# A change to a kernel

A Trainium2 kernel in raw Bass. Each change is traced through the code before it is run; then its result is given, and at the end why.

## The inputs

From the reference program:

~~~python
D_MODEL = 1024
BATCH = 1
SEQ = 128
DEPTH = 2
DEC_BATCH = 1
DEC_SEQ = 512
PAST_LEN = 128
GRID_W = 64
N_BRANCH = 3
BRANCH_W = D_MODEL // 2
HY_ORDER = 2
HY_WIDTH = BRANCH_W
HY_POS_BANDS = 16
HY_POS_DIM = 1 + 2 * HY_POS_BANDS
HY_FILT_HIDDEN = 64
HY_DECAY_TARGET = 1e-2
HY_FAST_DECAY = 0.3
HY_SLOW_DECAY = 1.5
NA_HEADS = 8
NA_HEAD_DIM = BRANCH_W // NA_HEADS
NA_WIN_ROWS = 8
NA_WIN_COLS = 16
DA_HEADS = 8
DA_HEAD_DIM = BRANCH_W // (2 * DA_HEADS)
DA_V_DIM = 2 * DA_HEAD_DIM
D_FF = -(-(8 * D_MODEL) // (3 * 256)) * 256
IN_W = 3 * HY_WIDTH + 3 * BRANCH_W + 3 * BRANCH_W + N_BRANCH * D_MODEL
ROPE_BASE = 10000.0
EPS = 1e-6
Q_BLOCK = 128
NEG_INF = -1e30
kernel_name = 'hybrid_diffusion_trunk_step'
~~~

The reference program's inputs, by name, type and shape:

~~~text
x_prompt: float32 [1, 128, 1024]
x_sample: float32 [1, 512, 1024]
cache_na_k: float32 [1, 2, 128, 8, 64]
cache_na_v: float32 [1, 2, 128, 8, 64]
cache_da_k: float32 [1, 2, 128, 8, 64]
cache_da_v: float32 [1, 2, 128, 8, 64]
c: float32 [1, 1024]
c_ctx: float32 [1024]
w_ada: float32 [2, 1024, 6144]
b_ada: float32 [2, 6144]
norm_mix: float32 [2, 1024]
norm_ffn: float32 [2, 1024]
w_in: float32 [2, 1024, 7680]
hy_conv_w: float32 [2, 3, 1536]
hy_conv_b: float32 [2, 1536]
hy_filt_w1: float32 [2, 33, 64]
hy_filt_b1: float32 [2, 64]
hy_filt_w2: float32 [2, 64, 64]
hy_filt_b2: float32 [2, 64]
hy_filt_w3: float32 [2, 64, 2048]
hy_filt_freq: float32 [2, 64]
hy_bias: float32 [2, 2, 512]
na_rpb: float32 [2, 8, 15, 31]
da_lambda: float32 [2, 4, 32]
da_subln: float32 [2, 64]
w_lift: float32 [2, 3, 512, 1024]
w_out: float32 [2, 1024, 1024]
w_ffn_in: float32 [2, 1024, 5632]
w_ffn_out: float32 [2, 2816, 1024]
norm_final: float32 [1024]
~~~

## The kernel

This version passes the check below. Parts that the changes do not touch are left out, as marked.

~~~python
import math
from contextlib import ExitStack
import numpy as np
import concourse.bass as bass
from concourse import mybir
F32 = mybir.dt.float32
F32R = mybir.dt.float32r
BF16 = mybir.dt.bfloat16
ALU = mybir.AluOpType
ACT = mybir.ActivationFunctionType
AX = mybir.AxisListType.X
DEPTH = 2
D = 1024
KD = D // 128
C = 128
L = 512
T = C + L
HALF = T // 2
NT = T // 128
BW = 512
KB = BW // 128
HEADS = 8
GW = 64
ROWS = L // GW
BLK = 16
DFF = 2816
KF = DFF // 128
KFH = KF // 2
FEAT = 33
HID = 64
EPS = 1e-6
NEG = -1e30
DA_SCALE = 32 ** -0.5
TW = T + 2
LAT0 = C + 1
N_UHY, N_NA, N_DA, N_MERGE, N_OUT = 12, 12, 12, 36, 8
N_FIN, N_FOUT = 2 * KFH, KFH
S_UHY = 0
S_NA = S_UHY + N_UHY
S_DA = S_NA + N_NA
S_MERGE = S_DA + N_DA
S_OUT = S_MERGE + N_MERGE
S_FFN = S_OUT + N_OUT
STRIPS = S_FFN + 2 * (N_FIN + N_FOUT)
N_ADA = 6 * KD
N_ADA1 = 2 * KD
ADA_SLOTS = 3
NA_BLOCKS = [[0, 1], [0, 1, 2], [1, 2, 3], [2, 3]]
NA_BIAS0 = [2, 1, 1, 0]
DA_SPANS = [((512, 640), (896, 1024)), ((0, 640), (896, 1536))]
MASK0 = [0, 2, 5, 8]
P_BADA, P_NMIX, P_NFFN, P_CW, P_CB, P_HB, P_END = 0, 48, 56, 64, 100, 112, 120
R_SUB, R_LAM, R_LI, R_END = 0, 64, 192, 194
W_LA, W_LB, W_CA, W_CB, W_EPS, W_M0, W_H0, W_END = 0, 1, 2, 3, 4, 5, 9, 11
def build(nc, a):
    ctx = ExitStack()
    with ctx:
        def sem(name):
            return ctx.enter_context(nc.semaphore(name))
        top = [-(-nc.sbuf_base // 32) * 32]
        def keep(name, shape, dt):
            size = int(np.prod(shape[1:])) * (2 if dt == BF16 else 4)
            t = nc.alloc_sbuf_tensor_at(name, list(shape), dt, offset=top[0])
            top[0] += -(-size // 32) * 32
            return t
        x = keep("x", [128, KD, T], F32)
        wraw = [keep(f"wraw{i}", [128, KD, 128], F32) for i in range(2)]
# ... lines 68 to 84 left out
        linv = keep("linv", [128, 16], F32)
        mods = keep("mods", [128, DEPTH, 2 * N_ADA1], F32)
        linvs = keep("linvs", [128, DEPTH, 16], F32)
        mx = keep("mx", [128, 4], F32)
# ... lines 89 to 96 left out
        def at(name, kib, shape, dt=F32):
            size = int(np.prod(shape[1:])) * (2 if dt == BF16 else 4)
            off = base + int(round(kib * 1024))
            assert off % 4 == 0 and off + size <= nc.sbuf_usable_end, (name, off + size)
            return nc.alloc_sbuf_tensor_at(name, list(shape), dt, offset=off)
        hhi = at("hhi", 0, [128, KD, T], F32R)
        hlo = at("hlo", 20, [128, KD, T], F32R)
        xin = at("xin", 0, [128, NT, D])
        hfull = at("hfull", 0, [128, NT, 4, BW])
        habs = at("habs", 40, [128, 2, 4, BW])
        heo = at("heo", 56, [128, NT, 2, BW])
        ctab = at("ctab", 76, [128, 4, L])
        stab = at("stab", 84, [128, 4, L])
# ... lines 110 to 112 left out
        csinv = at("csinv", 101, [128, C])
        decay = at("decay", 101.5, [128, NT, BW])
        hst = [at(f"hst{i}", 111.5 + 6 * i, [128, 3, BW]) for i in range(2)]
        feats = at("feats", 123.5, [FEAT, T])
        farg = at("farg", 126, [128, T])
        fk = at("fk", 128.5, [HID, T])
        habst = at("habst", 128.5, [128, BW])
        fw3 = at("fw3", 131, [128, 4, BW])
        fw1 = at("fw1", 139, [FEAT, HID])
        fw2 = at("fw2", 139.25, [HID, HID])
# ... lines 123 to 129 left out
        yhy_lo = at("yhy_lo", 40, [128, KB, T], F32R)
        zt = at("zt", 101.5, [128, NT, BW])
        yhy_hi = at("yhy_hi", 101.5, [128, KB, T], F32R)
        rawu = [at(f"rawu{i}", 111.5 + 2.625 * i, [128, TW + 2]) for i in range(2)]
        yr = [at(f"yr{i}", 116.75 + 4 * i, [128, 2, BW]) for i in range(2)]
        yt = at("yt", 124.75, [128, 4, BW])
        hld = [at(f"hld{i}", 132.75 + 6 * i, [128, 3, BW]) for i in range(2)]
        ztmp = [at(f"ztmp{i}", 144.75 + 2.625 * i, [128, TW]) for i in range(2)]
        naq = at("naq", 50.5, [128, KB, T])
        nak = at("nak", 60.5, [128, KB, T])
        yna_hi = at("yna_hi", 50.5, [128, KB, T], F32R)
        yna_lo = at("yna_lo", 60.5, [128, KB, T], F32R)
        nav = at("nav", 71, [128, NT, BW])
        nao = at("nao", 81, [128, NT, BW])
        nckt = at("nckt", 91, [128, BW])
        ncv = at("ncv", 93, [128, BW])
        nckT = at("nckT", 95, [128, KB, 128])
        nqz = [at(f"nqz{i}", 97 + i, [128, 2, 128]) for i in range(2)]
        bexp = at("bexp", 111.5, [128, HEADS, 5, 128])
        NRPB = 7 * 31 + 48
        rpbr = at("rpbr", 131.5, [128, HEADS, NRPB])
        nap = [at(f"nap{i}", 140 + 2 * i, [128, 512]) for i in range(2)]
        napt = [at(f"napt{i}", 144 + 2 * i, [128, 4, 128]) for i in range(2)]
        nkout = at("nkout", 148, [128, BW])
        nada = [at(f"nada{i}", 131.5 + 4 * i, [128, KD, 128]) for i in range(2)]
        daq = at("daq", 71, [128, KB, T])
        dak = at("dak", 81, [128, KB, T])
        yda_hi = at("yda_hi", 71, [128, KB, T], F32R)
        yda_lo = at("yda_lo", 81, [128, KB, T], F32R)
        dav = at("dav", 91, [128, NT, BW])
        dao = at("dao", 111.5, [128, NT, BW])
        dckt = at("dckt", 121.5, [128, BW])
        dcv = at("dcv", 123.5, [128, BW])
        dckT = at("dckT", 125.5, [128, KB, 128])
        dqz = [at(f"dqz{i}", 127.5 + 2 * i, [128, 4, 128]) for i in range(2)]
        dp1 = [at(f"dp1{i}", 133.5 + 5 * i, [128, 640]) for i in range(2)]
        dp2 = [at(f"dp2{i}", 136 + 5 * i, [128, 640]) for i in range(2)]
        dpt = [at(f"dpt{i}", 143.5 + 2.5 * i, [128, 5, 128]) for i in range(2)]
        dsw = at("dsw", 143.5, [128, L])
        draw = [at(f"draw{i}", 133.5 + 2.5 * i, [128, T]) for i in range(2)]
        dkout = at("dkout", 148.5, [128, BW])
        dosq = at("dosq", 125.5, [128, NT, BW])
        mghi = at("mghi", 111.5, [128, KD, T], F32R)
        mglo = at("mglo", 131.5, [128, KD, T], F32R)
# ... lines 174 to 181 left out
        PS = ctx.enter_context(nc.psum_tensor("PS", [128, 8, 512], F32))
        PSF = PS[:, :, :].rearrange("p b n -> p (b n)")
        spectra = nc.dram_tensor("spectra", [DEPTH, 2, NT, 128, 3, BW], F32, kind="Internal").ap()
        def pair(p):
            return PS[:, 2 * p:2 * p + 2, 0:HALF]
        def halves(ap):
            return ap.rearrange("p (h n) -> p h n", h=2)
        s_const = sem("consts_in")
        w_in = [sem(f"strip_in{i}") for i in range(2)]
# ... lines 191 to 209 left out
        s_hmm = sem("filter_sum")
        s_hev = sem("filter_kept")
        s_l1in = sem("filter_abs")
        s_l1 = sem("filter_l1")
        s_heo = sem("filter_even_odd")
        s_sp = sem("spectrum_sum")
        s_spev = sem("spectrum_kept")
        s_spout = [sem(f"spectrum_out{i}") for i in range(2)]
        s_mods = sem("mods_kept")
        s_layer_end = sem("layer_end")
        s_par = sem("params_in")
        s_tab = sem("tables_in")
        nada_in = [sem(f"late_ada_in{i}") for i in range(2)]
        nada_used = sem("late_ada_used")
        s_modr = sem("mod_ready")
        s_sq = sem("squares")
        s_ss = sem("square_sums")
        s_rt = sem("root")
        s_rs = sem("rstd_ready")
        s_t = sem("normed")
        s_hi = sem("h_hi")
        s_h = sem("h_ready")
        s_u = sem("uhy_sum")
        s_uraw = sem("uhy_raw")
        s_uconv = sem("uhy_conv")
# ... lines 235 to 270 left out
        s_dce = sem("da_turn_kept")
        s_dqz = sem("da_queries")
        s_lamv = sem("lambda_dots")
        s_lame = sem("lambda_exp")
        s_ds = sem("da_scores")
        s_dm = sem("da_max")
        s_dp = sem("da_probs")
        s_da = sem("da_diff")
        s_dt = sem("da_diff_turned")
        s_dpt = sem("da_pt_ready")
        s_dpv = sem("da_pv")
        s_do = sem("da_out_kept")
        s_dss = sem("da_square_sums")
# ... lines 284 to 309 left out
        layer_sems = range(s_layer_end.num, s_last.num + 1)
        def end_filters(eng, lay, clears=False):
            eng.drain().then_inc(s_filter_end, 1)
            if clears:
                eng.wait_ge(s_filter_end, 3)
                eng.sem_clear(filter_sems)
                eng.sem_inc(s_fcleared, 1)
            eng.wait_ge(s_fcleared, lay + 1)
        def end_layer(eng, lay, clears=False):
            eng.drain().then_inc(s_layer_end, 1)
            if clears:
                eng.wait_ge(s_layer_end, 3)
                eng.sem_clear(layer_sems)
                eng.sem_inc(s_cleared, 1)
            eng.wait_ge(s_cleared, lay + 1)
        block = ctx.enter_context(nc.Block())
        def grid(ap):
            return ap.rearrange("p (r b c) -> p b r c", r=ROWS, b=4)
        def rows_of(ap):
            return ap.rearrange("p (r c) -> p r c", c=BLK)
        def blocks_of(ap):
            return ap.rearrange("p (b r c) -> p b r c", b=4, c=BLK)
        @block.sync
        def _(sp):
# ... lines 334 to 342 left out
            with sp.Fori(0, DEPTH) as lay:
                for m in range(N_ADA1):
# ... lines 345 to 347 left out
                    sp.dma_start(ada[j][:, :, :].rearrange("p k n -> p (k n)"),
                                 a["w_ada"][lay, m]).then_inc(ada_in[j], 16)
                sp.wait_ge(s_fcleared, lay + 1)
                sp.sem_inc(s_sp_turn, 1)
# ... lines 352 to 359 left out
        def _(pool):
            pool.sem_inc(w_split, 2)
            with pool.Fori(0, DEPTH * STRIPS // 2) as i:
                for j in range(2):
                    pool.wait_ge(w_in[j], 16 * (i + 1))
                    pool.wait_ge(w_used, 2 * i + j + 2)
                    pool.sem_inc(s_turn, 1)
                    raw, hi, lo = (w[j][:, :, :].rearrange("p k n -> p (k n)") for w in (wraw, whi, wlo))
                    nc.gpsimd.tensor_scalar(hi, raw, 1.0, None, ALU.mult)
                    pool.drain()
                    nc.gpsimd.tensor_tensor(lo, raw, hi, ALU.subtract).then_inc(w_split, 1)
        @block.tensor
        def _(pe):
            pe.sem_inc(w_used, 2)
            def tiles_of(lay, idx, slot, work):
                pe.wait_ge(w_split, lay * STRIPS + idx + 3)
                for t, (kt, hi, lo, p, start, stop, done) in enumerate(work):
                    out = pair(p)
                    for m, (w, mv) in enumerate(((whi, hi), (whi, lo), (wlo, hi))):
                        for h in range(2):
                            ins = pe.matmul(out[:, h, :], w[slot][:, kt, :], mv[:, h * HALF:(h + 1) * HALF],
                                            start=start and m == 0, stop=stop and m == 2)
                            if t == m == h == 0:
                                ins.then_inc(w_used, 1)
                    if done is not None:
                        ins.then_inc(done, 1)
            def h_work(p, done):
                return [(k, hhi[:, k, :], hlo[:, k, :], p, k == 0, k == KD - 1,
                         done if k == KD - 1 else None) for k in range(KD)]
# ... lines 389 to 403 left out
            def norm_sums(waits):
                for k in range(KD):
                    pe.wait_ge(s_sq, waits + k + 1)
                    for h in range(2):
                        ins = pe.matmul(PS[:, h, 0:HALF], ones[:, :], sq[k % 2][:, h * HALF:(h + 1) * HALF],
                                        start=(k == 0), stop=(k == KD - 1))
                    ins.then_inc(s_ss, 1)
# ... lines 411 to 421 left out
            pe.wait_ge(s_table, 16 * 6)
            def ada_strip(lhs, ready, m, used):
                pe.wait_ge(*ready)
                for k in range(KD):
                    ins = pe.matmul(PS[:, 7, 2 * m:2 * m + 2], lhs[:, k, :], cs[:, k, :],
                                    start=(k == 0), stop=(k == KD - 1))
                ins.then_inc(used, 1)
            with pe.Fori(0, DEPTH) as lay:
                ada_n = [0]
                def ada_strips(n):
                    for _ in range(n):
                        m = ada_n[0]
                        if m == N_ADA1:
                            return
                        ada_n[0] += 1
                        j = m % ADA_SLOTS
                        ada_strip(ada[j], (ada_in[j], 16 * (m // ADA_SLOTS + 1)), m, ada_used)
# ... lines 439 to 451 left out
                for n in range(4 * NT):
# ... lines 453 to 455 left out
                    pe.matmul(PS[:, n % 4, :], farg[:, i * 128:(i + 1) * 128], fw3[:, q, :],
                              start=True, stop=True).then_inc(s_hmm, 1)
                    if n % 4 == 3:
                        ada_strips(1)
# ... lines 460 to 488 left out
            with pe.Fori(0, DEPTH) as lay:
# ... lines 490 to 501 left out
                for o in range(2):
# ... lines 503 to 517 left out
                    def forward(s, fc):
                        if s >= 2:
                            pe.wait_ge(s_y, 5 * o + s - 1)
                        for part, (lt, ct) in enumerate(((ctab, cctab), (stab, cstab))):
                            out = PS[:, 2 * (s % 2) + part, :]
                            if fc == 0:
                                ins = pe.matmul(out, ct[:, :], zt[:, 0, :], start=True, stop=True)
                            else:
                                for r in range(4):
                                    ins = pe.matmul(out, lt[:, r, (fc - 1) * 128:fc * 128], zt[:, 1 + r, :],
                                                    start=(r == 0), stop=(r == 3))
                        ins.then_inc(s_z, 1)
                    def inverse(s, fc):
                        pe.wait_ge(s_y, 5 * o + s + 1)
                        for c in range(KB):
                            for part, (lt, ct) in enumerate(((ctab, cctab), (sinv, csinv))):
# ... lines 534 to 537 left out
                                else:
                                    ins = pe.matmul(PS[:, 4 + c, :], w, lt[:, fc - 1, :],
                                                    start=(fc == 1 and part == 0), stop=(fc == 4 and part == 1))
                            if fc == 4:
                                ins.then_inc(s_inv, 1)
                        if fc == 0:
                            ins.then_inc(s_inv, 1)
                    for s, fc in enumerate(FC_ORDER):
                        forward(s, fc)
                        if s >= 1:
# ... lines 548 to 564 left out
                def na_scores(n):
                    qb, h = n // HEADS, n % HEADS
                    if n >= 2:
                        pe.wait_ge(s_np, n - 1)
                    pe.wait_ge(s_nqz, n // 2 + 1)
                    ch = h // 2
                    out = PS[:, n % 2, :]
                    q = nqz[n // 2 % 2][:, h % 2, :]
                    if qb == 0:
                        pe.matmul(out[:, 0:128], q, nak[:, ch, 0:C], start=True, stop=True).then_inc(s_ns, 1)
                        return
                    j = qb - 1
                    b0, nb = NA_BLOCKS[j][0], len(NA_BLOCKS[j])
                    lat0, cache0 = (128, 0) if j == 3 else (0, nb * 128)
                    lat = out[:, lat0:lat0 + nb * 128]
                    pe.matmul(lat, q, nak[:, ch, C + b0 * 128:C + (b0 + nb) * 128],
                              start=True, stop=False)
                    pe.matmul(lat, identb[:, :], maskb[:, MASK0[j]:MASK0[j] + nb, :], start=False, stop=True)
                    pe.matmul(out[:, cache0:cache0 + 128], q, nckT[:, ch, :],
                              start=True, stop=True).then_inc(s_ns, 1)
                def na_turn(n):
                    qb = n // HEADS
                    nk = 1 if qb == 0 else len(NA_BLOCKS[qb - 1]) + 1
                    pe.wait_ge(s_np, n + 1)
                    if n >= 2:
                        pe.wait_ge(s_npt, n - 1)
                    for i in range(nk):
                        ins = pe.transpose(PS[:, 2 + n % 2, i * 128:(i + 1) * 128],
                                           nap[n % 2][:, i * 128:(i + 1) * 128], ident[:, :])
                    ins.then_inc(s_nt, 1)
                def na_pv(n):
                    qb, h = n // HEADS, n % HEADS
                    pe.wait_ge(s_npt, n + 1)
                    if h == 0 and qb >= 2:
                        pe.wait_ge(s_no, qb - 1)
                    hc = slice(h * 64, (h + 1) * 64)
                    if qb == 0:
                        vs = [nav[:, 0, hc]]
                    else:
                        vs = [nav[:, 1 + b, hc] for b in NA_BLOCKS[qb - 1]]
                        vs = [ncv[:, hc]] + vs if qb == 4 else vs + [ncv[:, hc]]
                    for i, v in enumerate(vs):
                        ins = pe.matmul(PS[:, 4 + qb % 2, hc], napt[n % 2][:, i, :], v,
                                        start=(i == 0), stop=(i == len(vs) - 1))
                    ins.then_inc(s_npv, 1)
                na_scores(0)
                for n in range(40):
                    if n + 1 < 40:
                        na_scores(n + 1)
                    m = n - 2
                    if 0 <= m < N_ADA - N_ADA1:
                        ada_strip(nada[m % 2], (nada_in[m % 2], 16 * (m // 2 + 1)), m, nada_used)
                    na_turn(n)
                    if n >= 1:
                        na_pv(n - 1)
                na_pv(39)
                pe.wait_ge(s_modr, 2)
                for qb in range(NT):
                    pe.wait_ge(s_no, qb + 1)
                    if qb >= 2:
                        pe.wait_ge(s_yna, qb - 1)
                    for c in range(KB):
                        ins = pe.transpose(PS[:, 6 + qb % 2, c * 128:(c + 1) * 128],
                                           nao[:, qb, c * 128:(c + 1) * 128], ident[:, :])
# ... lines 629 to 633 left out
                        tiles_of(lay, S_DA + i * 4 + j, j % 2, h_work(j, s_dq))
                v_strips(lay, S_DA + 8, s_dv, (s_dqe, 12))
                pe.wait_ge(s_dcache, 32)
                for c in range(KB):
                    ins = pe.transpose(PS[:, 6, c * 128:(c + 1) * 128], dckt[:, c * 128:(c + 1) * 128], ident[:, :])
                ins.then_inc(s_dct, 1)
                pe.wait_ge(s_drope, 8)
                for c in range(KB):
                    ins = pe.transpose(PS[:, 7, c * 128:(c + 1) * 128], dak[:, c, 0:C], ident[:, :])
                ins.then_inc(s_dct, 1)
                pe.wait_ge(s_dve, 5)
                pe.wait_ge(s_dce, 2)
                def da_scores(n):
                    qb, ch = n // HEADS, n % HEADS // 2
                    pe.wait_ge(s_dqz, n // 2 + 1)
                    if n >= 2:
                        pe.wait_ge(s_dp, n - 1)
                    b = 3 * (n % 2)
                    q = [dqz[n // 2 % 2][:, 2 * (n % 2) + m, :] for m in range(2)]
                    for m in range(2):
                        ins = pe.matmul(PS[:, b + 1, 384 * m:384 * m + 128], q[m],
                                        dckT[:, ch, :] if qb else dak[:, ch, 0:C], start=True, stop=True)
                    if qb == 0:
                        ins.then_inc(s_ds, 2)
                        return
                    for m in range(2):
                        pe.matmul(PS[:, b + 2 * m, :], q[m], dak[:, ch, C:T], start=True, stop=True).then_inc(s_ds, 1)
                def da_turn(n):
                    pe.wait_ge(s_da, n + 1)
                    if n >= 1:
                        pe.wait_ge(s_dpt, n)
                    if n // HEADS:
                        for i in range(4):
                            pe.transpose(PS[:, 6, i * 128:(i + 1) * 128], dp1[n % 2][:, i * 128:(i + 1) * 128],
                                         ident[:, :])
                    if n >= 1:
                        pe.wait_ge(s_do, n)
                    pe.transpose(PS[:, 7, 0:128], dp1[n % 2][:, 512:640], ident[:, :]).then_inc(s_dt, 1)
                def da_pv(n):
                    qb, h = n // HEADS, n % HEADS
                    pe.wait_ge(s_dpt, n + 1)
                    hc = slice(h * 64, (h + 1) * 64)
                    vs = [(4, dav[:, 0, hc])] if qb == 0 else \
                        [(i, dav[:, 1 + i, hc]) for i in range(4)] + [(4, dcv[:, hc])]
                    for r, (i, v) in enumerate(vs):
                        ins = pe.matmul(PS[:, 7, 128:192], dpt[n % 2][:, i, :], v,
                                        start=(r == 0), stop=(r == len(vs) - 1))
                    ins.then_inc(s_dpv, 1)
                da_scores(0)
                for n in range(40):
                    if n + 1 < 40:
                        da_scores(n + 1)
                    if n >= 1:
                        da_pv(n - 1)
                    da_turn(n)
                da_pv(39)
                pe.wait_ge(s_don, 1)
                for qb in range(NT):
                    if qb >= 2:
                        pe.wait_ge(s_yda, qb - 1)
                    for c in range(KB):
                        ins = pe.transpose(PS[:, qb % 2, c * 128:(c + 1) * 128],
                                           dao[:, qb, c * 128:(c + 1) * 128], ident[:, :])
                    ins.then_inc(s_doT, 1)
                pe.wait_ge(s_yda, 5)
                ys = ((yhy_hi, yhy_lo), (yna_hi, yna_lo), (yda_hi, yda_lo))
                with pe.Fori(0, 2) as i:
                    for mp in range(2):
# ... lines 702 to 728 left out
                    def ffn_in(i, j, slot):
                        pe.wait_ge(s_gact, f * KFH + i * 2 + j + 1)
                        for u in range(2):
                            tiles_of(lay, s0 + (i * 2 + j) * 2 + u, (slot + u) % 2,
                                     h_work(2 * j + u, s_fi if u else None))
# ... lines 734 to 761 left out
        def _(act):
            A = nc.scalar.activation
            def norm_squares(waits, xwait):
                for k in range(KD):
                    if xwait is not None:
                        act.wait_ge(xwait[0], xwait[1] + k + 1)
                    if k >= 2:
                        act.wait_ge(s_ss, waits + k - 1)
                    A(sq[k % 2][:, :], x[:, k, :], ACT.Square).then_inc(s_sq, 1)
            def norm_root(waits):
                act.wait_ge(s_ss, waits + KD)
                A(halves(rstd[:, :]), PS[:, 0:2, 0:HALF], ACT.Sqrt, bias=wcol[:, W_EPS:W_EPS + 1],
                  scale=1.0 / D).then_inc(s_rt, 1)
            def norm_apply(waits, which):
                shift = 24 * which
                for k in range(KD):
                    act.wait_ge(s_t, waits + k + 1)
                    if k >= 2:
                        act.wait_ge(s_h, waits + k - 1)
                    for sgm, cols in enumerate((slice(0, C), slice(C, T))):
                        A(hf[k % 2][:, cols], tn[k % 2][:, cols], ACT.Identity,
                          bias=mod[:, shift + k, sgm:sgm + 1], scale=amod[:, which, k, sgm:sgm + 1])
                    act.drain()
                    A(hhi[:, k, :], hf[k % 2][:, :], ACT.Copy).then_inc(s_hi, 1)
# ... lines 786 to 825 left out
            with act.Fori(0, DEPTH) as lay:
# ... lines 827 to 853 left out
                for o in range(2):
                    def load_spectrum(s):
                        fc = FC_ORDER[s]
                        parts = 3 if fc < 2 else 2
                        u = 5 * o + s
                        if u >= 2:
                            act.wait_ge(s_y, u - 1)
                        act.dma_start(hld[u % 2][:, 0:parts, :], spectra[lay, o, fc, :, 0:parts, :]).then_inc(
                            s_hld[u % 2], 16)
# ... lines 863 to 869 left out
                    for c in range(KB):
                        if c >= 2:
                            act.wait_ge(s_zn, 4 * o + c - 1)
                        if o == 0 and c == 0:
                            act.wait_ge(s_uconv, 12)
                        A(ztmp[c % 2][:, 0:T + 1], uhy[:, c, 0:T + 1], ACT.Copy,
# ... lines 876 to 897 left out
                act.wait_ge(s_nct, 2)
                A(nkout[:, :], PS[:, 7, :], ACT.Copy).then_inc(s_nce, 1)
                act.wait_ge(s_nce, 2)
                act.dma_start(a["new_na_k"][lay], nkout[:, :]).then_inc(s_ko, 16)
                for n in range(40):
                    qb = n // HEADS
                    nk = 128 * (1 if qb == 0 else len(NA_BLOCKS[qb - 1]) + 1)
                    act.wait_ge(s_nm, n + 1)
                    if qb == 0 and n >= 2:
                        act.wait_ge(s_nt, n - 1)
                    src = PS[:, n % 2, 0:nk] if qb == 0 else nap[n % 2][:, 0:nk]
                    A(nap[n % 2][:, 0:nk], src, ACT.Exp, bias=nmx[:, n % 2:n % 2 + 1], scale=1.0,
                      accum_out=sums[:, 0, n:n + 1]).then_inc(s_np, 1)
                    if n < N_ADA - N_ADA1:
                        if n >= 2:
                            act.wait_ge(nada_used, n - 1)
                        act.dma_start(nada[n % 2][:, :, :].rearrange("p k n -> p (k n)"),
                                      a["w_ada"][lay, N_ADA1 + n]).then_inc(nada_in[n % 2], 16)
                for qb in range(NT):
                    act.wait_ge(s_noT, qb + 1)
                    src = PS[:, 6 + qb % 2, :]
                    A(yna_hi[:, :, qb * 128:(qb + 1) * 128], src.rearrange("p (c n) -> p c n", c=KB),
                      ACT.Copy).then_inc(s_nyhi, 1)
                act.wait_ge(s_yna, 5)
                act.wait_ge(s_ko, 16 * 2)
                act.dma_start(dckt[:, :], a["cache_da_k"][lay]).then_inc(s_dcache, 16)
                act.dma_start(dcv[:, :], a["cache_da_v"][lay]).then_inc(s_dcache, 16)
                act.wait_ge(s_lamv, 1)
                A(lamt[:, 66:68], lamt[:, 64:66], ACT.Exp).then_inc(s_lame, 1)
                for n in range(8):
# ... lines 928 to 936 left out
                act.wait_ge(s_dct, 1)
                A(dckT[:, :, :].rearrange("p c n -> p (c n)"), PS[:, 6, :], ACT.Copy).then_inc(s_dce, 1)
                act.wait_ge(s_dct, 2)
                A(dkout[:, :], PS[:, 7, :], ACT.Copy).then_inc(s_dce, 1)
                act.wait_ge(s_dce, 2)
                act.dma_start(a["new_da_k"][lay], dkout[:, :]).then_inc(s_ko, 16)
                def da_exp(n):
                    qb, b, q = n // HEADS, 3 * (n % 2), 2 * (n % 2)
                    act.wait_ge(s_dm, n + 1)
                    if n >= 2:
                        act.wait_ge(s_dt, n - 1)
                    (lo1, hi1), (lo2, hi2) = DA_SPANS[qb > 0]
                    A(dp1[n % 2][:, lo1:hi1], PSF[:, 512 * b + lo1:512 * b + hi1], ACT.Exp,
                      bias=nmx[:, q:q + 1], scale=DA_SCALE, accum_out=sum2[:, 2 * n:2 * n + 1])
                    A(dp2[n % 2][:, lo2 - 896:hi2 - 896], PSF[:, 512 * b + lo2:512 * b + hi2], ACT.Exp,
                      bias=nmx[:, q + 1:q + 2], scale=DA_SCALE,
                      accum_out=sum2[:, 2 * n + 1:2 * n + 2]).then_inc(s_dp, 1)
                def da_keep(n):
                    qb = n // HEADS
                    act.wait_ge(s_dt, n + 1)
                    if n >= 2:
                        act.wait_ge(s_dpv, n - 1)
                    lo = 0 if qb else 512
                    A(dpt[n % 2][:, :, :].rearrange("p i n -> p (i n)")[:, lo:640], PSF[:, 3072 + lo:3072 + 640],
                      ACT.Copy).then_inc(s_dpt, 1)
                da_exp(0)
                for n in range(40):
                    if n + 1 < 40:
                        da_exp(n + 1)
                    da_keep(n)
                act.wait_ge(s_dss, 1)
                A(ssq[:, :], ssq[:, :], ACT.Sqrt, bias=wcol[:, W_EPS:W_EPS + 1],
                  scale=1.0 / 64).then_inc(s_dsr, 1)
                for qb in range(NT):
                    act.wait_ge(s_doT, qb + 1)
                    A(yda_hi[:, :, qb * 128:(qb + 1) * 128], PS[:, qb % 2, :].rearrange("p (c n) -> p c n", c=KB),
                      ACT.Copy).then_inc(s_dyhi, 1)
                act.wait_ge(s_ko, 16 * 4)
                with act.Fori(0, 4) as i:
                    for b in range(3):
                        for m in range(2):
                            g = i * 6 + b * 2 + m
                            act.wait_ge(s_gate, g + 1)
# ... lines 980 to 990 left out
                    def ffn_act(i, j):
                        c = f * KFH + i * 2 + j
                        act.wait_ge(s_fi, c + 1)
                        act.wait_ge(s_gact, c + 1)
                        A(halves(silu[j][:, :]), pair(2 * j), ACT.Silu).then_inc(s_silu, 1)
                        act.wait_ge(s_gact, c + 3)
                        A(ahi[:, i * 2 + j, :], gact[j][:, :], ACT.Copy).then_inc(s_ahi, 1)
# ... lines 998 to 1005 left out
        def _(dve):
            V = nc.vector
# ... lines 1008 to 1011 left out
                def low(k):
                    dve.wait_ge(s_hi, waits + k + 1)
                    V.tensor_tensor(hlo[:, k, :], hf[k % 2][:, :], hhi[:, k, :], ALU.subtract).then_inc(s_h, 1)
# ... lines 1015 to 1032 left out
            with dve.Fori(0, DEPTH) as lay:
# ... lines 1034 to 1056 left out
                def even_odd(o):
                    for i in range(NT):
                        V.tensor_tensor(heo[:, i, 0, :], hfull[:, i, 2 * o, :], hfull[:, i, 2 * o + 1, :], ALU.add)
                        ins = V.tensor_tensor(heo[:, i, 1, :], hfull[:, i, 2 * o, :], hfull[:, i, 2 * o + 1, :],
                                              ALU.subtract)
                    ins.then_inc(s_heo, 1)
# ... lines 1063 to 1075 left out
                V.reciprocal(linvs[:, lay], PS[:, 6, 0:16])
                dve.wait_ge(ada_used, N_ADA1)
                V.tensor_copy(mods[:, lay], PS[:, 7, 0:2 * N_ADA1]).then_inc(s_mods, 1)
                end_filters(dve, lay, clears=True)
            def modulation(m0, m1, src):
                V.tensor_tensor(mod[:, m0:m1, :], src,
                                par[:, P_BADA + m0:P_BADA + m1].unsqueeze(2).broadcast_to([128, m1 - m0, 2]), ALU.add)
                dve.drain()
                w = m0 // N_ADA1
                g = par[:, P_NMIX + 8 * w:P_NMIX + 8 * w + 8].unsqueeze(2).broadcast_to([128, KD, 2])
                V.scalar_tensor_tensor(amod[:, w], mod[:, 24 * w + 8:24 * w + 16, :], 1.0, g,
                                       ALU.add, ALU.mult).then_inc(s_modr, 1)
            with dve.Fori(0, DEPTH) as lay:
# ... lines 1089 to 1160 left out
                def na_keep(n):
                    qb = n // HEADS
                    nk = 1 if qb == 0 else len(NA_BLOCKS[qb - 1]) + 1
                    dve.wait_ge(s_nt, n + 1)
                    if n >= 2:
                        dve.wait_ge(s_npv, n - 1)
                    V.tensor_copy(napt[n % 2][:, 0:nk, :].rearrange("p b n -> p (b n)"),
                                  PS[:, 2 + n % 2, 0:nk * 128]).then_inc(s_npt, 1)
                def na_out(qb):
                    dve.wait_ge(s_npv, 8 * qb + 8)
                    V.reciprocal(rsum[:, 0, 8 * qb:8 * qb + 8], sums[:, 0, 8 * qb:8 * qb + 8])
                    dve.drain()
                    V.tensor_tensor(nao[:, qb, :].rearrange("p (h d) -> p h d", h=HEADS),
                                    PS[:, 4 + qb % 2, :].rearrange("p (h d) -> p h d", h=HEADS),
                                    rsum[:, 0, 8 * qb:8 * qb + 8].unsqueeze(2).broadcast_to([128, HEADS, 64]),
                                    ALU.mult).then_inc(s_no, 1)
                def na_queries(u):
                    V.tensor_tensor(nqz[u % 2][:, :, :],
                                    naq[:, u % 4, u // 4 * 128:u // 4 * 128 + 128].unsqueeze(1).broadcast_to([128, 2, 128]),
                                    wcol[:, W_H0:W_H0 + 2].unsqueeze(2).broadcast_to([128, 2, 128]),
                                    ALU.mult).then_inc(s_nqz, 1)
# ... lines 1182 to 1184 left out
                for n in range(40):
                    na_max(n)
                    if n % 2 == 1 and n // 2 + 2 < 20:
                        na_queries(n // 2 + 2)
                    if n >= 1:
                        na_keep(n - 1)
                    if n >= 8 and n % 8 == 2:
                        na_out(n // 8 - 1)
                na_keep(39)
                na_out(4)
                dve.wait_ge(nada_used, N_ADA - N_ADA1)
                modulation(N_ADA1, N_ADA, PS[:, 7, 0:2 * (N_ADA - N_ADA1)].rearrange("p (m s) -> p m s", s=2))
                for qb in range(NT):
                    dve.wait_ge(s_nyhi, qb + 1)
# ... lines 1199 to 1210 left out
                for n in range(8):
                    dst, r = (daq, daq, daq, daq, dak, dak, dak, dak)[n], draw[n % 2]
                    dve.wait_ge(s_dqe, n + 1 + 4)
                    dve.drain()
# ... lines 1215 to 1220 left out
                    V.tensor_tensor(dst[:, n % 4, C:T], dst[:, n % 4, C:T], dsw[:, :], ALU.add).then_inc(s_drope, 1)
                def da_queries(u):
                    V.tensor_tensor(dqz[u % 2][:, :, :],
                                    daq[:, u % 4, u // 4 * 128:u // 4 * 128 + 128].unsqueeze(1).broadcast_to([128, 4, 128]),
                                    wcol[:, W_M0:W_M0 + 4].unsqueeze(2).broadcast_to([128, 4, 128]),
                                    ALU.mult).then_inc(s_dqz, 1)
                def da_max(n):
                    b, q = 3 * (n % 2), 2 * (n % 2)
                    for m, (lo, hi) in enumerate(DA_SPANS[n >= HEADS]):
                        dve.wait_ge(s_ds, 2 * n + m + 1)
                        V.tensor_reduce(mx[:, q + m:q + m + 1], PSF[:, 512 * b + lo:512 * b + hi], AX, ALU.max)
                    dve.drain()
                    V.tensor_scalar(nmx[:, q:q + 2], mx[:, q:q + 2], -DA_SCALE, None, ALU.mult).then_inc(s_dm, 1)
                def da_diff(n):
                    qb, c = n // HEADS, coef[:, n % 2:n % 2 + 1]
                    dve.wait_ge(s_dp, n + 1)
                    V.reciprocal(rsum2[:, 2 * n:2 * n + 2], sum2[:, 2 * n:2 * n + 2])
                    dve.drain()
                    V.scalar_tensor_tensor(c, sum2[:, 2 * n:2 * n + 1], rsum2[:, 2 * n + 1:2 * n + 2],
                                           lamt[:, 68:69], ALU.mult, ALU.mult)
                    dve.drain()
                    p1, p2 = dp1[n % 2], dp2[n % 2]
                    if qb:
                        V.scalar_tensor_tensor(p1[:, 0:512], p2[:, 128:640], c, p1[:, 0:512], ALU.mult, ALU.add)
                    V.scalar_tensor_tensor(p1[:, 512:640], p2[:, 0:128], c, p1[:, 512:640],
                                           ALU.mult, ALU.add).then_inc(s_da, 1)
                def da_out(n):
                    qb, h = n // HEADS, n % HEADS
                    dve.wait_ge(s_dpv, n + 1)
                    V.tensor_scalar(dao[:, qb, 64 * h:64 * h + 64], PS[:, 7, 128:192],
                                    rsum2[:, 2 * n:2 * n + 1], None, ALU.mult).then_inc(s_do, 1)
                dve.drain()
                da_queries(0)
                da_max(0)
                da_queries(1)
                for n in range(40):
                    da_diff(n)
                    if n + 1 < 40:
                        da_max(n + 1)
                    if n % 2 == 1 and n // 2 + 2 < 20:
                        da_queries(n // 2 + 2)
                    if n >= 1:
                        da_out(n - 1)
                da_out(39)
                dve.drain()
                V.tensor_tensor(dosq[:, :, :], dao[:, :, :], dao[:, :, :], ALU.mult)
                dve.drain()
                V.tensor_reduce(ssq[:, :], dosq[:, :, :].rearrange("p t (h d) -> p (t h) d", h=HEADS), AX,
                                ALU.add).then_inc(s_dss, 1)
                dve.wait_ge(s_dsr, 1)
                V.reciprocal(ssq[:, :], ssq[:, :])
                V.tensor_scalar(lamt[:, 0:64], rep[:, R_SUB:R_SUB + 64], rep[:, R_LI + 1:R_LI + 2], None, ALU.mult)
                dve.drain()
                o3 = dao[:, :, :].rearrange("p t (h d) -> p (t h) d", h=HEADS)
                V.tensor_tensor(o3, o3, ssq[:, :].unsqueeze(2).broadcast_to([128, 40, 64]), ALU.mult)
                dve.drain()
# ... lines 1277 to 1304 left out
                def add_to_x(m, p, gate, done):
                    p0, p1 = PS[:, 2 * p, :], PS[:, 2 * p + 1, :]
                    for src, cols, sgm in ((p0[:, 0:C], slice(0, C), 0), (p0[:, C:HALF], slice(C, HALF), 1),
                                           (p1[:, 0:HALF], slice(HALF, T), 1)):
                        ins = V.scalar_tensor_tensor(x[:, m, cols], src, mod[:, gate + m, sgm:sgm + 1],
                                                     x[:, m, cols], ALU.mult, ALU.add)
                    ins.then_inc(done, 1)
# ... lines 1312 to 1316 left out
                for f in range(2):
                    def ffn_mul(i, j):
                        c = f * KFH + i * 2 + j
                        dve.drain()
                        dve.wait_ge(s_silu, c + 1)
                        V.tensor_tensor(halves(gact[j][:, :]), halves(silu[j][:, :]), pair(2 * j + 1),
                                        ALU.mult).then_inc(s_gact, 1)
                        dve.wait_ge(s_ahi, c + 1)
                        V.tensor_tensor(alo[:, i * 2 + j, :], gact[j][:, :], ahi[:, i * 2 + j, :],
                                        ALU.subtract).then_inc(s_act, 1)
# ... lines 1327 to 1330 left out
                    for m in range(KD):
                        dve.wait_ge(s_f, f * 8 + m + 1)
                        add_to_x(m, m % 4, 40, s_xf)
                end_layer(dve, lay, clears=True)
            dve.wait_ge(s_rt, 1)
            V.reciprocal(rstd[:, :], rstd[:, :])
# ... lines 1337 to 1345 left out
        def _(sp):
            for n in range(2 * NT):
                i, g = n // 2, n % 2
                sp.wait_ge(s_yo, n + 1)
                sp.dma_start(a["y"][:, i, g * 512:(g + 1) * 512], yo[:, i, g * 512:(g + 1) * 512]).then_inc(s_out, 16)
            sp.wait_ge(s_out, 16 * 10)
SPECTRA = [("A", 0), ("B", 0), ("alt", 0), ("A", 1), ("B", 1), ("alt", 1),
           ("A", 2), ("B", 2), ("A", 3), ("B", 3), ("A", 4), ("B", 4)]
FC_ORDER = [1, 2, 3, 4, 0]
MAGIC = 1.5 * 2.0 ** 23
def _two_pi_parts():
    rest, parts = 2 * math.pi, []
    for bits in (10, 10):
        scale = 2.0 ** (bits - math.ceil(math.log2(rest)))
        part = math.floor(rest * scale) / scale
        parts.append(part)
        rest -= part
    return parts + [float(np.float32(rest))]
TWO_PI = _two_pi_parts()
PI_BELOW = float(np.nextafter(np.float32(math.pi), np.float32(0)))
def grid_rows(src):
    return bass.AP(src.tensor, src.offset, [list(src.ap[0]), [31, ROWS], [1, BLK]])
TOKENS = np.arange(L).reshape(ROWS, 4, BLK).transpose(1, 0, 2).reshape(-1)
# ... lines 1369 to 1373 left out
    def tables(size):
        k = np.arange(size)
        ang = np.pi * ((k[:, None] * k[None, :]) % (2 * size)) / size
        cos, sin = np.cos(ang).astype(f), np.sin(ang).astype(f)
        fwd, inv = sin.copy(), sin.copy()
        fwd[:, 0] = inv[0, :] = 1 - 2 * (k % 2)
        return cos, fwd, inv
# ... lines 1381 to 1424 left out
def kernel(**inputs):
# ... lines 1426 to 1434 left out
    def chunks(v):
        v = v.reshape(v.shape[:-1] + (-1, 128))
        return np.moveaxis(v, -1, 0).reshape(128, -1)
    def cols(w, c0, k=KD):
        return w[:, c0:c0 + 128].reshape(k, 128, 128).transpose(1, 0, 2).reshape(128, -1)
# ... lines 1440 to 1488 left out
    for k, v in n.items():
        v = np.ascontiguousarray(v)
        arrays[f"in_{k}"] = v
        aps[k] = nc.dram_tensor(f"in_{k}", v.shape, mb.dt.from_np(v.dtype), kind="ExternalInput").ap()
    for k, s in outs.items():
        aps[k] = nc.dram_tensor(f"out_{k}", s, mb.dt.float32, kind="ExternalOutput").ap()
# ... lines 1495 to 1498 left out
    nak, nav, dak, dav = (np.asarray(r[f"out_{k}"]) for k in ("new_na_k", "new_na_v", "new_da_k", "new_da_v"))
# ... lines 1500 to 1503 left out
~~~

## The check

Each version is built for the chip and then run in the instruction-level simulator with its race detector on. The run must end, and the outputs must be finite and agree with the reference within bounds. A version can fail by a data race, a semaphore race, a deadlock, NaN or inf, wrong values, a read of memory that it has not written, or a refusal by the build. The simulator fills memory that was never written with NaN and refuses most reads of bytes that still belong to an earlier tile. The race detector takes semaphore waits and drains, with what follows from them, as order. Queue order serves between TensorE's matmuls and transposes, except in the row-tile case below; on another engine it does not order a compute instruction's write after an earlier compute instruction's read, whatever the distance. It also counts as data races, when nothing orders them, two engines on one PSUM bank and 32-partition quadrant, reads included; two matmuls from different row tiles of one tiling mode into one bank and quadrant; and two Pool instructions in which different Q7 cores both read or both write the same 16 partitions, the cores being counted from each operand's start partition. A wait on an engine's compute instruction covers its earlier compute instructions. Most reads of SBUF or PSUM bytes last written under another tensor's name are refused, padding included.

## Change 1, to the kernel above

~~~diff
--- before.py
+++ after.py
@@ -45,6 +45,7 @@
 N_ADA = 6 * KD
 N_ADA1 = 2 * KD
 ADA_SLOTS = 3
+NADA_SLOTS = 3
 NA_BLOCKS = [[0, 1], [0, 1, 2], [1, 2, 3], [2, 3]]
 NA_BIAS0 = [2, 1, 1, 0]
 DA_SPANS = [((512, 640), (896, 1024)), ((0, 640), (896, 1536))]
@@ -150,8 +151,8 @@
         rpbr = at("rpbr", 131.5, [128, HEADS, NRPB])
         nap = [at(f"nap{i}", 140 + 2 * i, [128, 512]) for i in range(2)]
         napt = [at(f"napt{i}", 144 + 2 * i, [128, 4, 128]) for i in range(2)]
-        nkout = at("nkout", 148, [128, BW])
-        nada = [at(f"nada{i}", 131.5 + 4 * i, [128, KD, 128]) for i in range(2)]
+        nkout = at("nkout", 99, [128, BW])
+        nada = [at(f"nada{i}", k, [128, KD, 128]) for i, k in enumerate((131.5, 135.5, 148))]
         daq = at("daq", 71, [128, KB, T])
         dak = at("dak", 81, [128, KB, T])
         yda_hi = at("yda_hi", 71, [128, KB, T], F32R)
@@ -219,7 +220,7 @@
         s_layer_end = sem("layer_end")
         s_par = sem("params_in")
         s_tab = sem("tables_in")
-        nada_in = [sem(f"late_ada_in{i}") for i in range(2)]
+        nada_in = [sem(f"late_ada_in{i}") for i in range(NADA_SLOTS)]
         nada_used = sem("late_ada_used")
         s_modr = sem("mod_ready")
         s_sq = sem("squares")
@@ -613,7 +614,8 @@
                         na_scores(n + 1)
                     m = n - 2
                     if 0 <= m < N_ADA - N_ADA1:
-                        ada_strip(nada[m % 2], (nada_in[m % 2], 16 * (m // 2 + 1)), m, nada_used)
+                        ada_strip(nada[m % NADA_SLOTS], (nada_in[m % NADA_SLOTS], 16 * (m // NADA_SLOTS + 1)), m,
+                                  nada_used)
                     na_turn(n)
                     if n >= 1:
                         na_pv(n - 1)
@@ -643,20 +645,21 @@
                 ins.then_inc(s_dct, 1)
                 pe.wait_ge(s_dve, 5)
                 pe.wait_ge(s_dce, 2)
-                def da_scores(n):
+                def da_scores(n, first):
                     qb, ch = n // HEADS, n % HEADS // 2
-                    pe.wait_ge(s_dqz, n // 2 + 1)
-                    if n >= 2:
-                        pe.wait_ge(s_dp, n - 1)
                     b = 3 * (n % 2)
                     q = [dqz[n // 2 % 2][:, 2 * (n % 2) + m, :] for m in range(2)]
-                    for m in range(2):
-                        ins = pe.matmul(PS[:, b + 1, 384 * m:384 * m + 128], q[m],
-                                        dckT[:, ch, :] if qb else dak[:, ch, 0:C], start=True, stop=True)
-                    if qb == 0:
-                        ins.then_inc(s_ds, 2)
-                        return
-                    for m in range(2):
+                    if first:
+                        pe.wait_ge(s_dqz, n // 2 + 1)
+                        if n >= 2:
+                            pe.wait_ge(s_dp, n - 1)
+                        for m in range(2):
+                            ins = pe.matmul(PS[:, b + 1, 384 * m:384 * m + 128], q[m],
+                                            dckT[:, ch, :] if qb else dak[:, ch, 0:C], start=True, stop=True)
+                        if qb == 0:
+                            ins.then_inc(s_ds, 2)
+                    if qb:
+                        m = 0 if first else 1
                         pe.matmul(PS[:, b + 2 * m, :], q[m], dak[:, ch, C:T], start=True, stop=True).then_inc(s_ds, 1)
                 def da_turn(n):
                     pe.wait_ge(s_da, n + 1)
@@ -679,14 +682,16 @@
                         ins = pe.matmul(PS[:, 7, 128:192], dpt[n % 2][:, i, :], v,
                                         start=(r == 0), stop=(r == len(vs) - 1))
                     ins.then_inc(s_dpv, 1)
-                da_scores(0)
+                for n in range(2):
+                    da_scores(n, True)
+                    da_scores(n, False)
                 for n in range(40):
-                    if n + 1 < 40:
-                        da_scores(n + 1)
-                    if n >= 1:
-                        da_pv(n - 1)
+                    if n + 2 < 40:
+                        da_scores(n + 2, True)
                     da_turn(n)
-                da_pv(39)
+                    if n + 2 < 40:
+                        da_scores(n + 2, False)
+                    da_pv(n)
                 pe.wait_ge(s_don, 1)
                 for qb in range(NT):
                     if qb >= 2:
@@ -909,10 +914,11 @@
                     A(nap[n % 2][:, 0:nk], src, ACT.Exp, bias=nmx[:, n % 2:n % 2 + 1], scale=1.0,
                       accum_out=sums[:, 0, n:n + 1]).then_inc(s_np, 1)
                     if n < N_ADA - N_ADA1:
-                        if n >= 2:
-                            act.wait_ge(nada_used, n - 1)
-                        act.dma_start(nada[n % 2][:, :, :].rearrange("p k n -> p (k n)"),
-                                      a["w_ada"][lay, N_ADA1 + n]).then_inc(nada_in[n % 2], 16)
+                        j = n % NADA_SLOTS
+                        if n >= NADA_SLOTS:
+                            act.wait_ge(nada_used, n - NADA_SLOTS + 1)
+                        act.dma_start(nada[j][:, :, :].rearrange("p k n -> p (k n)"),
+                                      a["w_ada"][lay, N_ADA1 + n]).then_inc(nada_in[j], 16)
                 for qb in range(NT):
                     act.wait_ge(s_noT, qb + 1)
                     src = PS[:, 6 + qb % 2, :]
@@ -960,10 +966,11 @@
                     A(dpt[n % 2][:, :, :].rearrange("p i n -> p (i n)")[:, lo:640], PSF[:, 3072 + lo:3072 + 640],
                       ACT.Copy).then_inc(s_dpt, 1)
                 da_exp(0)
+                da_exp(1)
                 for n in range(40):
-                    if n + 1 < 40:
-                        da_exp(n + 1)
                     da_keep(n)
+                    if n + 2 < 40:
+                        da_exp(n + 2)
                 act.wait_ge(s_dss, 1)
                 A(ssq[:, :], ssq[:, :], ACT.Sqrt, bias=wcol[:, W_EPS:W_EPS + 1],
                   scale=1.0 / 64).then_inc(s_dsr, 1)
@@ -1251,16 +1258,18 @@
                                     rsum2[:, 2 * n:2 * n + 1], None, ALU.mult).then_inc(s_do, 1)
                 dve.drain()
                 da_queries(0)
+                da_queries(1)
                 da_max(0)
-                da_queries(1)
+                da_max(1)
+                da_queries(2)
                 for n in range(40):
                     da_diff(n)
-                    if n + 1 < 40:
-                        da_max(n + 1)
-                    if n % 2 == 1 and n // 2 + 2 < 20:
-                        da_queries(n // 2 + 2)
                     if n >= 1:
                         da_out(n - 1)
+                    if n + 2 < 40:
+                        da_max(n + 2)
+                    if n % 2 == 1 and (n + 5) // 2 < 20:
+                        da_queries((n + 5) // 2)
                 da_out(39)
                 dve.drain()
                 V.tensor_tensor(dosq[:, :, :], dao[:, :, :], dao[:, :, :], ALU.mult)
~~~

### Trace

1. The hunks in order.
 - New constant `NADA_SLOTS = 3`.
 - `nkout` moves from 148 to 99 KiB. `nada` gets a third slot at 148.
 - `nada_in` becomes three semaphores.
 - PE strip indices and waits go modulo 3.
 - `da_scores(n, first)` is split in two.
 - The PE differential loop looks two heads ahead, with `da_pv(n)` in its own trip.
 - ACT `w_ada` loads go modulo 3.
 - ACT runs `da_exp` two ahead, after `da_keep`.
 - DVE runs `da_max` and `da_queries` further ahead, with `da_out(n - 1)` before `da_max(n + 2)`.

2. Space. A `nada` slot is 8·128·4 = 4096 bytes, so the slots are 131.5–135.5, 135.5–139.5 and 148–152 KiB. The highest printed end before was `mglo`, 131.5 + 20 = 151.5. The growth over that is 512 bytes. The base comes from omitted lines, so the total against `sbuf_usable_end` cannot be formed; a small doubt remains here.

3. Does the third slot hit anything alive in this phase? `nap` is 140–144 and `napt` 144–148; `bexp` ends at 131.5. Slot 2 starts where `napt1` stops. An earlier tenant is `ztmp1`, 147.375–149.88, whose readers come before the scores. ACT's load n=2 follows `act.wait_ge(s_nm, n + 1)`, a DVE count that covers DVE's earlier reads. Later tenants include `dkout` at 148.5 and `dpt1` (146–148.5). ACT writes them after `s_dct` 2 and `s_dt`, both from PE after its last strip. No overlap in time.

4. Does `nkout` at 99–101 hit anything? `nqz1` ends at 99 and `csinv` starts at 101. Among the tenants that share those bytes:
 - The transform tables before (the exact ones are in omitted lines): ACT writes `nkout` after `s_nct` 2, which PE raises after its `inverse` matmuls, and the wait covers them.
 - `dav`, 91–101, whose fifth tile is exactly 99–101: the outgoing DMA from `nkout` must finish first. ACT runs `act.wait_ge(s_ko, 16 * 2)` before its eight-trip query/key loop. PE's `v_strips(lay, S_DA + 8, s_dv, (s_dqe, 12))` needs `s_dqe` 12, and DVE's use of `draw` n at `n + 1 + 4` puts trip 7 at 12. The increments sit in omitted ACT lines; taking that loop as their source, the chain closes. `v_strips` itself is left out.
 
 `nkout` is written in full, 512 columns, before its DMA reads it, so no stale name is read.

5. Late strips. Slot 0 takes m = 0, 3, …, 30; slot 1 takes 1, …, 31; slot 2 takes 2, …, 29. The PE wait for m=3 is `nada_in[0]` ≥ 32, for m=31 `nada_in[1]` ≥ 176: eleven loads, correct. The ACT load n=3 waits for `nada_used` 1, so strip 0 is read; n=31 waits for 29, so strip 28, its slot's previous user, is read. Each slot has its own semaphore with one load in flight, as the Trainium skill's DMA page asks (one semaphore per in-flight slot). PE trip n wants strip n−2, loaded in ACT trip n−2, so no cycle forms. The new semaphore lies between `s_layer_end` and `s_last` in creation order, so `layer_sems` clears it.

6. `s_ds` counts. For heads 0–7 the first part adds 2 and the second adds nothing. From head 8 the first part writes bank b+1 twice, then bank b, and adds 1; the second writes b+2 and adds 1. `da_max(n)` waits for 2n+1, then 2n+2. Its first span (0, 640) is bank b and the start of b+1, both written by then. Could PE's late m=1 matmul collide with that read? It goes to b+2 only. The second span reads b+1 and b+2 after both increments. Counts match.

7. First trips, looking for a cycle.
 - PE does scores 0 and 1 on `s_dqz` 1. DVE has done max 0, max 1 and queries 2; ACT exp 0 and 1 follow.
 - Trip 0: PE scores(2) wants `s_dqz` 2 and `s_dp` 1, both available. `da_turn(0)` wants `s_da` 1; DVE's `da_diff(0)` needs only `s_dp` 1. ACT `da_keep(0)` follows `s_dt` 1, then `da_pv(0)` on `s_dpt` 1. DVE max(2) has `s_ds` 6; exp(2) follows.
 - Middle trip n=10: scores(12, True) wants `s_dqz` 7, and query 6 is issued in DVE trip 7. `s_dp` 11 comes from exp(10), in ACT trip 8. `da_turn(10)` wants `s_da` 11 and `s_do` 10. DVE gives both before it blocks in max(12), which needs the second half of scores(12) after the turn. Had `da_out(9)` stood after max(12), PE and DVE would have blocked each other; it stands before. `s_dpv` 10 came from PE trip 9.
 - Last trips 38, 39: no scores, max or exp. `da_pv(39)` waits for `s_dpt` 40, then `da_out(39)` runs. Nothing cycles.

8. PSUM banks. Scores(k) reuse banks of k−2 after `s_dp` k−1; that exp itself waited for `s_dm` k−1, so both readers are past. For bank 6, `da_turn(n)` waits for `s_dpt` n. For bank 7, the transpose also waits for `s_do` n, so `da_out(n−1)` has finished before it, and ACT's `da_keep(n)` starts after `s_dt` n+1. `da_pv(n)` writes bank 7 only after `s_dpt` n+1. Thus ACT and DVE never read bank 7 together. Matmul groups each close before another starts in that bank, so no `start` clears an open sum.

9. SBUF reuse.
 - `queries(u)` with u=(n+5)/2 overwrites the slot of heads 2u−4 and 2u−3 = n+2; the max(n+2) just before waited for `s_ds` 2n+6, covering both halves' reads. In the prologue, queries 2 follows max(1)'s wait for 4. The last is n=33, u=19.
 - `nmx` slot n%2 is rewritten by max(n+2) after `da_diff(n)` waited for `s_dp` n+1.
 - `mx` and `coef` reuse on DVE has the drains of `da_diff` between.
 - `dp1`/`dp2`: exp(n+2) waits for `s_dt` n+1, behind which lies `s_da` n+1.
 - `dpt`: keep(n) waits for `s_dpv` n−1.
 
 Each reuse has its wait.

10. Forecast: a pass. The riskiest new access is `nkout` under `dav`'s last tile, closed by `act.wait_ge(s_ko, 16 * 2)` ahead of the `s_dqe` counts that `v_strips` needs. The next is PE's delayed second score against DVE's `da_max`, closed by placing `da_out(n - 1)` first. What could still fail lies in omitted lines: the space total and the exact `s_dqe` increments.

Verdict before the run: it passes the check (chance of passing: 86 in 100).

### Result

The version passed the check.

## Why change 1 passed

A near version deadlocked:

~~~text
DeadlockException: Deadlock detected!
simulate(): machine quiescent with 7 timeline(s) still parked — deadlock:
  Core 0: PE waits for DVE, DVE waits for PE.
  The program has branches, so an instruction said to be still to come may never run.
  Core 0: PE is stuck at I-3533 (EventSemaphore, just before kernel.py:657): da_queries (Sem190) is 19 and must be >= 20. DVE I-9356 (TensorTensor, kernel.py:1230) adds 1 on each pass of its loop, and DVE is stuck in that loop at I-9927; 18 more instructions would add to it.
[cut]
~~~

From that version to this one:

~~~diff
--- before.py
+++ after.py
@@ -1262,4 +1262,5 @@
                 da_max(0)
                 da_max(1)
+                da_queries(2)
                 for n in range(40):
                     da_diff(n)
~~~

The tightest place is the query count. `da_scores` waits `pe.wait_ge(s_dqz, n // 2 + 1)`, so head 38 needs 20. The loop guard `n % 2 == 1 and (n + 5) // 2 < 20` issues u = 3 (n = 1) to 19 (n = 33), which is 17 increments. The prologue must therefore supply three: `da_queries(0)`, `da_queries(1)` and `da_queries(2)`.

The near version lacks the last, so only 19 come. Its message says so: `da_queries (Sem190) is 19 and must be >= 20`. PE stops before the scores of head 38, in its trip n = 36. DVE is likely stopped at I-9927 in `da_max(38)`, whose `s_ds` those scores must raise.

The missing call would also leave heads 4 and 5 reading u = 0 queries in `dqz[0]`, because query 3 lifts the count to the 3 they wait for. No run shows those values; the deadlock is what was reported.

The added write is ordered: `da_max(1)` waits for `s_ds` 4, so PE has read `dqz[0]` for heads 0 and 1 before query 2 replaces it. The deciding rule, that the increments must reach the largest wait, comes from the code; the message confirms it.

A second cycle is avoided by `da_out(n - 1)` before `da_max(n + 2)`, since `da_turn(n)` needs `s_do` n before the late score. The reverse order was not run.

On a chip. No chip run of this version is shown, and a pass in the simulator leaves that open.

The trace in hindsight. The forecast was right. Steps 7 and 9 carry it: they place query 2 in the prologue, query 6 in DVE trip 7 and the last at n = 33, u = 19, and show why `da_out` must precede `da_max`. Recounted, these hold, as do the strip waits 32 and 176 and the `s_ds` counts. The trace never added the query increments up to the 20 that head 38 needs, though its parts give 3 + 17. Step 4 rested on left-out lines for the `s_dqe` increments, the tables before `nkout` and the raising of `s_nct`; step 2 on the unseen base. The pass settles the space doubt and, for the simulator's run, the order of `nkout` against `dav`.

To carry over. When a producer is moved further ahead of its consumer, add prologue and loop increments together against the largest wait, and check that each slot index is produced once. Then check that no early wait stands before an increment its own producer needs.
